# A change to a kernel

A Trainium2 kernel in Tile. Each change is traced through the code before it is run; then its result is given, and at the end why.

## The inputs

From the reference program:

~~~python
D_MODEL = 2048
BATCH = 1
SEQ = 256
DEPTH = 1
GLA_VALUE_WIDTH = D_MODEL // 2
GLA_HEADS = 4
GLA_DV = GLA_VALUE_WIDTH // GLA_HEADS
GLA_DK = GLA_DV // 2
GLA_KEY_WIDTH = GLA_HEADS * GLA_DK
GLA_GATE_RANK = 16
GLA_GATE_NORMALIZER = 16.0
HGRN_WIDTH = D_MODEL // 2
HGRN_EXPAND = 128
HGRN_HEADS = HGRN_WIDTH // HGRN_EXPAND
HGRN_DV = HGRN_WIDTH // HGRN_HEADS
CHUNK = 64
D_FF = 5504
EPS = 1e-6
SPLIT_SIZES = (
    GLA_KEY_WIDTH,
    GLA_KEY_WIDTH,
    GLA_VALUE_WIDTH,
    GLA_VALUE_WIDTH,
    GLA_GATE_RANK,
    HGRN_WIDTH,
    HGRN_WIDTH,
    HGRN_WIDTH,
    HGRN_WIDTH,
    D_MODEL,
    D_MODEL,
)
IN_WIDTH = 2 * GLA_KEY_WIDTH + 2 * GLA_VALUE_WIDTH + GLA_GATE_RANK + 4 * HGRN_WIDTH + 2 * D_MODEL
kernel_name = "hybrid_gla_hgrn2_macaron_sandwich"
_drawn_inputs = setup_inputs
def setup_inputs(seed: int = 0) -> dict:
    key = jax.random.key(seed)
    ks = jax.random.split(key, 24)
    def dense(k, shape, fan_in):
        return jax.random.normal(k, shape, jnp.float32) * (fan_in ** -0.5)
    def gain(k, shape):
        return 1.0 + 0.05 * jax.random.normal(k, shape, jnp.float32)
    return {
        "x": jax.random.normal(ks[0], (BATCH, SEQ, D_MODEL), jnp.float32),
        "ffn1_pre_norm": gain(ks[1], (DEPTH, D_MODEL)),
        "ffn1_w_gate": dense(ks[2], (DEPTH, D_MODEL, D_FF), D_MODEL),
        "ffn1_w_up": dense(ks[3], (DEPTH, D_MODEL, D_FF), D_MODEL),
        "ffn1_w_down": dense(ks[4], (DEPTH, D_FF, D_MODEL), D_FF),
        "ffn1_post_norm": gain(ks[5], (DEPTH, D_MODEL)),
        "mix_pre_norm": gain(ks[6], (DEPTH, D_MODEL)),
        "w_in": dense(ks[7], (DEPTH, D_MODEL, IN_WIDTH), D_MODEL),
        "gla_w_gk_up": dense(ks[8], (DEPTH, GLA_GATE_RANK, GLA_KEY_WIDTH), GLA_GATE_RANK),
        "gla_b_gk": 0.02 * jax.random.normal(ks[9], (DEPTH, GLA_KEY_WIDTH), jnp.float32),
        "gla_norm": gain(ks[10], (DEPTH, GLA_DV)),
        "hgrn_lb_logits": 0.1 * jax.random.normal(ks[11], (DEPTH + 1, HGRN_WIDTH), jnp.float32),
        "hgrn_norm": gain(ks[12], (DEPTH, HGRN_DV)),
        "w_branch_gla": dense(ks[13], (DEPTH, GLA_VALUE_WIDTH, D_MODEL), GLA_VALUE_WIDTH),
        "w_branch_hgrn": dense(ks[14], (DEPTH, HGRN_WIDTH, D_MODEL), HGRN_WIDTH),
        "b_branch_gates": 0.02 * jax.random.normal(ks[15], (DEPTH, 2, D_MODEL), jnp.float32),
        "w_out": dense(ks[16], (DEPTH, D_MODEL, D_MODEL), D_MODEL),
        "mix_post_norm": gain(ks[17], (DEPTH, D_MODEL)),
        "ffn2_pre_norm": gain(ks[18], (DEPTH, D_MODEL)),
        "ffn2_w_gate": dense(ks[19], (DEPTH, D_MODEL, D_FF), D_MODEL),
        "ffn2_w_up": dense(ks[20], (DEPTH, D_MODEL, D_FF), D_MODEL),
        "ffn2_w_down": dense(ks[21], (DEPTH, D_FF, D_MODEL), D_FF),
        "ffn2_post_norm": gain(ks[22], (DEPTH, D_MODEL)),
    }
def setup_inputs(seed=0):
    import zlib
    import numpy as np
    out = dict(_drawn_inputs(seed))
    spreads = {}
    factors = {'gla_b_gk': 8.0, 'hgrn_lb_logits': 8.0, 'b_branch_gates': 8.0, 'ffn2_post_norm': 3.583}
    for name, (base, spread) in spreads.items():
        noise = np.random.default_rng([zlib.crc32(name.encode()), seed]).standard_normal(out[name].shape)
        drawn = base * np.exp(spread * noise) if base else spread * noise
        out[name] = __import__('jax').numpy.asarray(drawn.astype(out[name].dtype))
    for name, factor in factors.items():
        out[name] = (out[name] * factor).astype(out[name].dtype)
    return out
~~~

## The kernel

This version passes the check below. Parts that the changes do not touch are left out, as marked.

~~~python
from contextlib import ExitStack, nullcontext
import concourse.bass as bass
import concourse.tile as tile
from concourse import mybir
from concourse._compat import with_exitstack
F32 = mybir.dt.float32
F32R = mybir.dt.float32r
BF16 = mybir.dt.bfloat16
U8 = mybir.dt.uint8
U16 = mybir.dt.uint16
AF = mybir.ActivationFunctionType
ALU = mybir.AluOpType
AX = mybir.AxisListType
P = 128
D = 2048
NT = 2
KT = D // P
DFF = 5504
FKT = DFF // P
FIRST = DFF // 512 * 512
EPS = 1e-6
CB = 512
GATE_NORMALIZER = 16.0
LEVELS = (1, 2, 4, 8, 16, 32, 64)
TAIL = 4
LINE = 256
RW = 2 * CB
STEPS = ((3, 2, 2, 2), (6, 1, 1, 1))
RING = 5
AHEAD = 3
SUMS = (2, 4, 6)
FOUR = (2, 4, 5, 6)
DSUMS = (3, 7, 11, 15)
DMORE = ((9, 19), (5, 13))
DTAIL = 7
O_GQ, O_GK, O_GV, O_GO, O_CODE = 0, 512, 1024, 2048, 3072
O_HQ, O_HF, O_HI, O_HO, O_ZG, O_ZH = 3088, 4112, 5136, 6160, 7184, 9232
class Side:
    WAITS = "waits"
    def __init__(self):
        self.light, self.heavy, self.due, self.full = [], [], False, False
        self.fast = False
    def _step(self, queue, g):
        try:
            return next(g)
        except StopIteration:
            queue.remove(g)
    def spawn(self, g):
        self.light.append(g)
        self._step(self.light, g)
    def pump(self):
        for g in list(self.light):
            self._step(self.light, g)
        self.due = not self.light if self.fast else len(self.heavy) < 2 or not self.due
        if self.due and not self.full:
            steps = 0
            for g in list(self.heavy):
                steps += self._step(self.heavy, g) != Side.WAITS
                if steps == 2:
                    break
    def flush(self):
        while self.light:
            for g in list(self.light):
                self._step(self.light, g)
    def until(self, ready):
        while not ready():
            self.pump()
@with_exitstack
def kernel_body(ctx: ExitStack, tc: tile.TileContext, a: dict, out: bass.AP):
    nc = tc.nc
    side = Side()
    const = ctx.enter_context(tc.tile_pool(name="const", bufs=1))
    hpool = ctx.enter_context(tc.tile_pool(name="hpool", bufs=1))
    tpool = ctx.enter_context(tc.tile_pool(name="tpool", bufs=1))
    ring = ctx.enter_context(tc.tile_pool(name="ring", bufs=RING))
    rows = ctx.enter_context(tc.tile_pool(name="rows", bufs=3))
    small = ctx.enter_context(tc.tile_pool(name="small", bufs=4))
    work = ctx.enter_context(tc.tile_pool(name="work", bufs=2))
    psum = ctx.enter_context(tc.tile_pool(name="psum", bufs=8, space=bass.MemoryType.PSUM))
    dram = ctx.enter_context(tc.tile_pool(name="dram", bufs=1, space=bass.MemoryType.DRAM))
    uid, last, first_ops = [0], [None], []
    def nm(s):
        uid[0] += 1
        return f"{s}_{uid[0]}"
    def ps_tile(s="ps"):
        return psum.tile([P, CB], F32, tag="ps", name=nm(s))
    h = [[hpool.tile([P, CB], F32, name=f"h{t}_{n}") for n in range(4)] for t in range(NT)]
    away = [[dram.tile([P, CB], F32, name=f"away{t}_{n}") for n in range(4)] for t in range(NT)]
    nhalf = const.tile([P, 4], F32, name="nhalf")
    nc.vector.memset(nhalf, -0.5)
    warm = const.tile([P, 1], F32, name="warm")
    wcols = const.tile([P, 3, KT], F32, name="wcols")
    wcol = wcols[:, 0, :]
    ident = const.tile([P, P], F32, name="ident")
    small.tile([P, 32], F32, tag="fill", name="fill", bufs=1)
    def ring_alloc(w):
        hi, lo = [ring.tile([P, RW], F32R, tag=s, name=nm(s))[:, :2 * w]
                  .rearrange("p (i c) -> p i c", i=2) for s in ("whi", "wlo")]
        return [(hi, lo)]
    def wload(src: bass.AP, w: int, apart=False):
        raw = ring.tile([P, RW], F32, tag="raw", name=nm("raw"))[:, :2 * w].rearrange(
            "p (i c) -> p i c", i=2)
        for i in range(2) if apart else [slice(0, 2)]:
            nc.sync.dma_start(raw[:, i, :], src[:, i, :])
        return raw, apart
    def wchunk(src: bass.AP, w: int, alloc=ring_alloc, raw=None):
        raw, apart = raw or wload(src, w)
        parts = alloc(w)
        if len(parts) == 1:
            hi, lo = parts[0]
            for i in range(2) if apart else [slice(0, 2)]:
                split_into(hi[:, i, :], lo[:, i, :], raw[:, i, :])
            return [(hi[:, i, :], lo[:, i, :]) for i in range(2)]
        for i, (hi, lo) in enumerate(parts):
            split_into(hi, lo, raw[:, i, :])
        return parts
    def split_into(hi, lo, src):
        last[0] = nc.scalar.activation(hi, src, AF.Copy)
        with tc.issue_after(first_ops.pop().ins) if first_ops else nullcontext():
            nc.vector.tensor_tensor(lo, src, hi.bitcast(F32), op=ALU.subtract)
    def mm3(ps, x, w, start, stop):
        (xhi, xlo), (whi, wlo) = x, w
        nc.tensor.matmul(ps, lhsT=xhi, rhs=whi, start=start, stop=False)
        nc.tensor.matmul(ps, lhsT=xlo, rhs=whi, start=False, stop=False)
        nc.tensor.matmul(ps, lhsT=xhi, rhs=wlo, start=False, stop=stop)
    def gemm_block(w_dram, c0, w, lhs, nkt=KT, held=None, raws=(), ready=()):
        raws, ready = list(raws), list(ready)
        nb = -(-w // CB)
        step = 2 // nb
        pss = [[ps_tile(f"mm{t}") for _ in range(nb)] for t in range(NT)]
        def chunk(k0, alloc):
            if ready:
                return ready.pop(0)
            raw = raws.pop(0) if raws else None
            src = w_dram[k0 * P:(k0 + step) * P, c0:c0 + w]
            return wchunk(src.rearrange("(k p) c -> p k c", p=P) if nb == 1 else
                          src.rearrange("p (n c) -> p n c", n=nb), w // nb, alloc, raw)
        def mm(t, k0, parts):
            for i, part in enumerate(parts):
                kt = k0 + i % step
                mm3(pss[t][i // step][:, :w // nb], lhs(t, kt), part, kt == 0, kt == nkt - 1)
# ... lines 142 to 147 left out
        else:
            kept = []
            for i, k0 in enumerate(range(0, nkt, 2)):
                kept.append((k0, chunk(k0, ring_alloc if i < RING else held)))
                mm(0, *kept[-1])
                side.pump()
# ... lines 154 to 158 left out
    def four_sums(a11, a12, a21, a22, d, s2, s3, s4):
        nc.vector.tensor_tensor(d, a22, a21, op=ALU.subtract)
        nc.vector.scalar_tensor_tensor(s2, d, -1.0, a11, op0=ALU.mult, op1=ALU.subtract)
        nc.vector.tensor_tensor(s3, a11, a21, op=ALU.subtract)
        nc.vector.tensor_tensor(s4, a12, s2, op=ALU.add)
    def operand_sums(x, new_part, out, more=True):
        yield
        for units in [SUMS] + [(u,) for u in FOUR if more and u not in SUMS]:
            if units[0] in out:
                continue
            n = len(units)
            us = slice(units[0], units[-1] + 1, units[1] - units[0] if n > 1 else 1)
            ab = row_tile("sums").rearrange("p i c -> p (i c)")[:, :4 * n * P].rearrange(
                "p (t u k) -> p t u k", t=NT, u=n)
# ... lines 173 to 179 left out
            four_sums(*[ab[:, t, :, i * P:(i + 1) * P] for t in range(NT) for i in range(2)],
                      *[s[:, m] for m in range(4)])
            for j, u in enumerate(units):
                yield
                hi, lo = new_part(0), new_part(1)
                split_into(hi, lo, s[:, :, j, :])
                out[u] = hi, lo
    def part_of(sums):
        def part(name, u):
            hi, lo = sums[u]
            i = ("d", "s2", "s3", "s4").index(name)
            return hi[:, i, :], lo[:, i, :]
        return part
    def add(o, x, y, op=ALU.add):
        return nc.vector.tensor_tensor(o, x, y, op=op)
    class Blocks:
        def __init__(self, block, w, lhs, part):
            self.block, self.w, self.lhs, self.part = block, w, lhs, part
            self.c = [[ps_tile(f"c{t}{i}") for i in range(2)] for t in range(NT)]
            self.p, self.begun = {}, set()
        def product(self, key, x, wp, stop=False):
            ps = self.p[key] if key in self.p else self.c[key[0]][key[1]]
            mm3(ps[:, :self.w], x, wp, key not in self.begun, stop)
            self.begun.add(key)
        def plain(self, kts, t, i, parts, stop=False):
            for kt, wp in zip(kts, parts):
                self.product((t, i), self.lhs(t, kt), wp, stop and kt == kts[-1])
        def seven(self, u, end):
            w, k0 = self.w, 2 * u
            ra, rb = [ring.tile([P, RW], F32, tag="raw", name=nm("raw"))[:, :2 * w]
# ... lines 210 to 222 left out
            summed = add(wsum[:, 2, :], rb[:, 0, :], rb[:, 1, :])
            last[0] = nc.scalar.activation(hi[:, 2, :], wsum[:, 2, :], AF.Copy)
            with tc.issue_after(summed.ins):
                add(alo, ra, ahi.bitcast(F32), ALU.subtract)
            add(blo, rb, bhi.bitcast(F32), ALU.subtract)
            add(lo, wsum, hi.bitcast(F32), ALU.subtract)
            first, second, third = [[(part[0][:, i, :], part[1][:, i, :]) for i in range(n)]
                                    for part, n in (((ahi, alo), 2), ((bhi, blo), 2), ((hi, lo), 3))]
            if not self.p:
                for name in ("p1", "p6", "p5", "p7"):
                    self.p[name] = ps_tile(name)
# ... lines 234 to 242 left out
        def share(self):
            w = self.w
            p1, p5, p6, p7 = [self.p[s][:, :w] for s in ("p1", "p5", "p6", "p7")]
            t0, t1 = row_tile("psum"), row_tile("psum")
            r00, ru, r10 = [t0[:, i, :w] for i in range(3)]
            nc.scalar.copy(r00, p1)
            add(ru, r00, p6)
            add(r10, ru, p7)
            add(t1[:, 0:2, :w], t0[:, 1:3, :w], p5.unsqueeze(1).broadcast_to([P, 2, w]))
            self.r = {(0, 0): (r00, ALU.add), (1, 0): (r10, ALU.add),
                      (0, 1): (t1[:, 0, :w], ALU.subtract), (1, 1): (t1[:, 1, :w], ALU.subtract)}
        def close(self, t, i, out=None):
            c = self.c[t][i]
            out = c if out is None else out
            add(out[:, :self.w], c[:, :self.w], *self.r[t, i])
            return out
    def first_of(w_dram, c0, w=CB):
        def chunk(i):
            return wchunk(w_dram[2 * i * P:2 * (i + 1) * P, c0:c0 + w]
                          .rearrange("(k p) c -> p k c", p=P), w)
        return chunk
    def gemm_pair(ws, w, lhs, sums, ready=(), following=(), raws=(), sevens=SUMS,
# ... lines 265 to 269 left out
        def split(i, k0):
            return wchunk(None, w, raw=raws.pop(0)) if raws else first_of(*ws[i], w)(k0 // 2)
        steps = [(u, i) for u in range(nu) if u not in sevens for i in range(2)]
        if late:
            at = range(6, 6 + 2 * len(sevens), 2)
        elif len(sevens) > len(SUMS):
            at = range(3, 3 + 2 * len(sevens), 2)
        else:
# ... lines 278 to 281 left out
        for j, (u, i) in enumerate(steps):
            side.fast = late
            if any(i is None for _, i in steps[j:j + 2]):
                side.full = True
            if i is None:
# ... lines 287 to 289 left out
            parts = ready.pop(0) if ready else split(i, k0)
            if (u, i) == (nu - 1, 0) and sevens:
                ready = [split(1, k0)]
                b.share()
# ... lines 294 to 302 left out
    def row_tile(s, dt=F32):
        return rows.tile([P, 3, CB], dt, tag="row", name=nm(s))
    def load_bcast(t, name, n, after):
        with tc.issue_after(after.ins):
            nc.scalar.dma_start(t, a[name][:, n * CB:(n + 1) * CB].broadcast_to([P, CB]))
    def rstd(ss, n, width, tag):
        v = small.tile([P, width], F32, tag=f"{tag}v", name=nm("v"))
        nc.gpsimd.tensor_scalar(v, ss, 1.0 / n, EPS, op0=ALU.mult, op1=ALU.add)
        r = small.tile([P, width], F32, tag=f"{tag}r", name=nm("r"))
        nc.gpsimd.tensor_tensor(r, v, nhalf[:, :width], op=ALU.pow)
        return r
    def transpose4(dst_ps, src, n=4):
        for i in range(n):
            end = nc.tensor.transpose(dst_ps[:, i * P:(i + 1) * P], src[:, i * P:(i + 1) * P],
                                      ident)
        return end
    def tiles4(x):
        return x.rearrange("p (k c) -> p k c", c=P)
    def new_xT():
        x = [None] * NT, [None] * NT, [0] * NT
        for t in range(NT):
            alloc_xT(x, t)
        return x
    def alloc_xT(x, t):
        for part, s in zip(x, ("xhi", "xlo")):
            part[t] = tpool.tile([P, KT, P], F32R, tag=f"{s}{t}", name=nm(f"{s}{t}"))
    def lhs_of(x):
        def lhs(t, kt):
            side.until(lambda: x[2][t] > kt)
            return x[0][t][:, kt, :], x[1][t][:, kt, :]
        return lhs
    def to_T(x, t, n, src, col=None):
        ps = ps_tile()
        transpose4(ps, src)
        sl = slice(4 * n, 4 * n + 4)
        v = tiles4(ps)
        if col is not None:
            v = tiles4(work.tile([P, CB], F32, tag="tmp", name=nm("u"), bufs=3))
            nc.vector.tensor_tensor(v, tiles4(ps), col[:, sl].unsqueeze(2).broadcast_to([P, 4, P]),
                                    op=ALU.mult)
        split_into(x[0][t][:, sl, :], x[1][t][:, sl, :], v)
        x[2][t] = 4 * n + 4
    def rstd4(ss, scale, tag, eng=nc.gpsimd):
        c = 1.0 / (D * scale * scale)
        v = small.tile([P, 4], F32, tag=f"{tag}v", name=nm("v"))
        nc.gpsimd.tensor_tensor(v[:, 0:1], ss[:, 0:1], ss[:, 1:2], op=ALU.add)
        nc.gpsimd.tensor_tensor(v[:, 1:2], v[:, 0:1], ss[:, 2:3], op=ALU.add)
        nc.gpsimd.tensor_scalar(v[:, 2:3], v[:, 1:2], c, EPS / (scale * scale),
                                op0=ALU.mult, op1=ALU.add)
        eng.tensor_scalar(v[:, 3:4], ss[:, 3:4], c, v[:, 2:3], op0=ALU.mult, op1=ALU.add)
        r = small.tile([P, 1], F32, tag=f"{tag}r", name=nm("r"))
        nc.gpsimd.tensor_tensor(r, v[:, 3:4], nhalf[:, :1], op=ALU.pow)
        return r
    def square(src, ss, n):
        sq = work.tile([P, CB], BF16, tag="sq", name=nm("sq"), bufs=1)
        nc.scalar.activation(sq, src, AF.Square, accum_out=ss[:, n:n + 1])
    def first_norm(x, rs, idling, x_sums):
        ss = [small.tile([P, 4], F32, tag="ss2", name=nm("ss2")) for _ in range(NT)]
# ... lines 361 to 377 left out
        for n, t, steps in ((1, 0, 1), (1, 1, 1), (2, 0, 2), (2, 1, 1), (3, 0, 2), (3, 1, 1)):
            for _ in range(steps):
                yield
            to_T(x, t, n, h[t][n], wcol)
        done = last[0]
        for n in range(4):
            for t in range(NT):
# ... lines 385 to 389 left out
        wrows = work.tile([P, CB], F32, tag="tmp", name="wrows", bufs=3)
# ... lines 391 to 395 left out
        for i in range(2):
            nc.tensor.transpose(tp[:, i * KT:(i + 1) * KT], wrows[:KT, i * P:(i + 1) * P],
                                ident[:KT, :KT])
        nc.vector.tensor_copy(wcols[:, 1:3, :],
                              tp[:, :2 * KT].rearrange("p (i k) -> p i k", i=2))
    def settled(t, acc, ss, scale, pre, nxt, rs):
        r1 = rstd4(ss, scale, "n1", nc.vector if pre is None and t == NT - 1 else nc.gpsimd)
        def settle(n):
            nc.vector.scalar_tensor_tensor(h[t][n], acc[t][n], r1, h[t][n],
                                           op0=ALU.mult, op1=ALU.add)
        if pre is None:
            for n in range(4):
                settle(n)
                eng = nc.sync if n % 2 else nc.scalar
                eng.dma_start(out[t * P:(t + 1) * P, n * CB:(n + 1) * CB], h[t][n])
            return
        ss2 = small.tile([P, 4], F32, tag="ss2", name=nm("ss2"))
        alloc_xT(nxt, t)
        settle(0)
        settle(1)
        for n, steps in enumerate(STEPS[t]):
            for _ in range(steps):
                yield
            to_T(nxt, t, n, h[t][n], pre)
            if n < 2:
                settle(n + 2)
            else:
                for m in (2 * n - 4, 2 * n - 3):
                    square(h[t][m], ss2, m)
        rs[t] = rstd4(ss2, 1.0, f"n2{t}")
    def out_proj(w_dram, nkt, lhs, post, scale, pre, homes, following):
        acc = [[None] * 4 for _ in range(NT)]
        wpost, free = [], []
        nxt, rs, ready = ([None] * NT, [None] * NT, [0] * NT), [None, None], []
        def load(kt, hf, alloc=ring_alloc):
            return wchunk(w_dram[kt * P:(kt + 1) * P, hf * 1024:(hf + 1) * 1024]
                          .rearrange("p (n c) -> p n c", n=2), CB, alloc)
        def mm(t, n, kt, parts):
            if acc[t][n] is None:
                acc[t][n] = ps_tile(f"acc{t}{n}")
            mm3(acc[t][n], lhs(t, kt), parts[n % 2], kt == 0, kt == nkt - 1)
        order = [(kt, hf) for hf in range(2) for kt in range(2)]
        order += [(kt, hf) for kt in range(2, nkt - TAIL) for hf in range(2)]
        for i, (kt, hf) in enumerate(order):
            parts = load(kt, hf)
            if 6 <= i < 10:
                if not free:
                    t3 = row_tile("row")
                    free += [t3[:, j, :] for j in range(3)]
                wpost.append(free.pop(0))
                load_bcast(wpost[-1], post, i - 6, last[0])
            for t in range(NT):
                for n in (2 * hf, 2 * hf + 1):
                    mm(t, n, kt, parts)
            if i == 1:
                side.flush()
        tail = [[(kt, load(kt, hf, homes[hf * TAIL + i]))
                 for i, kt in enumerate(range(nkt - TAIL, nkt))] for hf in range(2)]
        for t in range(NT):
            ss = small.tile([P, 4], F32, tag="ss", name=nm("ss"))
            for n in range(4):
                for i, (kt, parts) in enumerate(tail[n // 2]):
                    mm(t, n, kt, parts)
                    if i == TAIL // 2 - 1:
                        side.pump()
                square(acc[t][n], ss, n)
                nc.vector.tensor_tensor(acc[t][n], acc[t][n], wpost[n], op=ALU.mult)
                if following is not None and t == 0 and n < AHEAD:
                    ready.append(following(n))
                side.pump()
            side.spawn(settled(t, acc, ss, scale, pre, nxt, rs))
        return nxt, rs, ready
    def down_proj(w_dram, nkt, lhs, sums_of, post, pre, wpost, ys, homes, following):
        acc = [[None] * 4 for _ in range(NT)]
        nxt, rs, ready = ([None] * NT, [None] * NT, [0] * NT), [None, None], []
        ss = [small.tile([P, 4], F32, tag="ss", name=nm("ss")) for _ in range(NT)]
        parts = {}
        def split(hf, kt, alloc=ring_alloc):
            return wchunk(w_dram[kt * P:(kt + 1) * P, hf * 1024:(hf + 1) * 1024]
                          .rearrange("p (n c) -> p n c", n=2), CB, alloc)
        def weigh(t, n):
            square(acc[t][n], ss[t], n)
            o = acc[t][n]
            if n < 2:
                o = ys()
            elif at_end(t, n):
                o = tmp()
            nc.vector.tensor_tensor(o, acc[t][n], wpost[n], op=ALU.mult)
            acc[t][n] = o
        def at_end(t, n):
            return pre is None and (t, n) == (NT - 1, 3)
        def tmp():
            return work.tile([P, CB], F32, tag="tmp", name=nm("y"), bufs=3)
        ahead = []
        for hf in range(2):
            lhs_h = lhs()
            b = Blocks(lambda i, kt: w_dram[kt * P:(kt + 1) * P,
                                            (2 * hf + i) * CB:(2 * hf + i + 1) * CB],
                       CB, lhs_h, part_of(parts))
            n = nkt - DTAIL if hf else nkt
            units = sorted(DSUMS + DMORE[hf])
            kt = 0
            while kt < n:
                u = kt // 2
                if kt % 2 == 0 and u + 1 in units and u + 1 not in parts:
                    parts[u + 1] = sums_of(u + 1)
                if u in units:
                    b.seven(u, u == units[-1])
                    kt += 2
                    continue
                chunk = ahead.pop(0) if ahead else split(hf, kt)
                if kt == 2 * units[-1] + 2:
                    ahead = [split(hf, kt + 1)]
                    b.share()
                if not hf and kt in (8, 9, 10, 11):
                    load_bcast(wpost[kt - 8], post, kt - 8, last[0])
                for t in range(NT):
                    for i in range(2):
                        b.plain((kt,), t, i, chunk[i:i + 1], kt == nkt - 1)
                if not hf and kt == 1:
                    side.flush()
                kt += 1
            if not hf:
                ahead = [split(1, kt) for kt in range(2)]
                for t in range(NT):
                    for i in range(2):
                        acc[t][i] = b.close(t, i)
                        weigh(t, i)
        tail = []
        for i, kt in enumerate(range(nkt - DTAIL, nkt)):
            tail.append((kt, split(1, kt, homes[i])))
            lhs_h(0, kt)
        for t in range(NT):
            for n in (2, 3):
                for i, (kt, chunk) in enumerate(tail):
                    b.plain((kt,), t, n - 2, chunk[n - 2:n - 1], kt == nkt - 1)
                    if i % 2:
                        side.pump()
                    if following is not None and t == 0 and i == 3 * (n - 2):
                        ready.append(following(len(ready)))
                acc[t][n] = b.close(t, n - 2, tmp() if at_end(t, n) else None)
                weigh(t, n)
                if following is not None and (t, n) == (0, 2):
                    ready.append(following(len(ready)))
                side.pump()
            side.spawn(settled(t, acc, ss[t], 0.5, pre, nxt, rs))
        return nxt, rs, ready
    def ffn(pre, x, rs, post, pre_next, begin=None, ready=(), then=None):
        with ExitStack() as fctx:
            fwork = fctx.enter_context(tc.tile_pool(name=nm("fwork"), bufs=2, reuse_waits="tile"))
            fpool = fctx.enter_context(tc.tile_pool(name=nm("fpool"), bufs=1, reuse_waits="tile"))
            sums = {}
            def new_part(i):
                s = ("hkhi", "hklo")[i]
                return fwork.tile([P, 2, NT * P], F32R, tag=s, name=nm(s), bufs=4)
            def x_sums():
                return operand_sums(
                    x, lambda i: tiles4(new_part(i).rearrange("p i c -> p (i c)")), sums)
            raws = begin(x_sums) if begin else ()
            def held(w):
                hi, lo = [fpool.tile([P, 2, w], F32R, tag="hT", name=nm("held"), bufs=11)
                          for _ in range(2)]
                return [(hi, lo)]
            xl = lhs_of(x)
            hT = {}
            blocks = [FIRST] + list(range(0, FIRST, CB))
            def finish(t, f0, w, u, s):
                n = w // P
                nc.vector.scalar_tensor_tensor(s[:, :w], u[:, :w], rs[t], s[:, :w],
                                               op0=ALU.mult, op1=ALU.mult)
                yield
                halves = fwork.tile([P, 2 * CB], U16, tag="halves", name=nm("halves"))
                nc.scalar.activation(halves[:, :2 * w].rearrange("p (h f) -> p h f", h=2),
                                     s.bitcast(U16)[:, :2 * w].rearrange("p (f h) -> p h f", h=2),
                                     AF.Copy)
                turned = work.tile([P, 8, P], U16, tag="tmp", name=nm("turned"), bufs=3)
                nc.scalar.dma_start_transpose(turned[:, :2 * n, :], halves[:, :2 * w])
                for _ in range(6):
                    yield
                dst = hT[f0 // CB].bitcast(U16)[:, :n, 2 * t * P:2 * (t + 1) * P]
                src = turned[:, :2 * n, :].rearrange("p (h j) k -> p h j k", h=2)
                nc.scalar.activation(dst.rearrange("p j (k h) -> p h j k", h=2), src, AF.Copy)
            for j, f0 in enumerate(blocks):
                w = min(CB, DFF - f0)
                following = [first_of(a[pre + s], f1) for f1 in blocks[j + 1:j + 2]
                             for s in ("_w_gate", "_w_up")]
                if j or begin:
                    g, u, ready = gemm_pair(
                        [(a[pre + "_w_gate"], f0), (a[pre + "_w_up"], f0)], w, xl, sums, ready,
                        following, () if j else raws, (FOUR if j % 2 else SUMS) if j else ())
                else:
                    g = gemm_block(a[pre + "_w_gate"], f0, w, xl, held=held, ready=ready)
                    ready = ()
                s = []
                for t in range(NT):
                    st = fwork.tile([P, CB], F32, tag="silu", name=nm("silu"))
                    nc.scalar.activation(st[:, :w], g[t][:, :w], AF.Silu, scale=rs[t])
                    s.append(st)
                if not (j or begin):
                    side.spawn(x_sums())
                    u = gemm_block(a[pre + "_w_up"], f0, w, xl)
                hT[f0 // CB] = fpool.tile([P, 4, NT * P], F32, tag="hT", name=nm("hT"), bufs=11)
                for t in range(NT):
                    side.spawn(finish(t, f0, w, u[t], s[t]))
            def lhs():
                parts = {}
                def get(t, kt):
                    g2 = kt // 2
                    if g2 not in parts:
                        n = min(2, FKT - g2 * 2)
                        hi, lo = new_part(0), new_part(1)
                        c = g2 % 2 * 2
                        split_into(hi[:, :n, :], lo[:, :n, :], hT[g2 // 2][:, c:c + n, :])
                        parts[g2] = hi, lo
                    hi, lo = parts[g2]
                    return hi[:, kt % 2, t * P:(t + 1) * P], lo[:, kt % 2, t * P:(t + 1) * P]
                return get
            def in_x(s, dt):
                return tpool.tile([P, 4, CB], dt, tag=s, name=nm("held"))
            wpost = in_x("xlo1", F32)
            def sums_of(u):
                v = hT[u // 2][:, u % 2 * 2:u % 2 * 2 + 2, :]
                f = row_tile("sums")[:, 0, :]
                four_sums(v[:, 0, :P], v[:, 1, :P], v[:, 0, P:], v[:, 1, P:],
                          *[f[:, k * P:(k + 1) * P] for k in range(4)])
                if any(u in more for more in DMORE):
                    hi, lo = [new_part(i).rearrange("p i c -> p (i c)") for i in range(2)]
                elif u != DSUMS[-1]:
                    home = in_x(("xhi0", "xlo0", "xhi1")[DSUMS.index(u)], F32R)
                    hi, lo = home[:, 0, :], home[:, 1, :]
                else:
                    hi, lo = [work.tile([P, CB], F32R, tag="tmp", name=nm("sums"), bufs=3)
                              for _ in range(2)]
                split_into(hi, lo, f)
                return tiles4(hi), tiles4(lo)
            def held_x(w):
                v = in_x("xhi1", F32R)
                return [(v[:, 0:2, :], v[:, 2:4, :])]
            ytags = ["halves", "halves", "silu", "silu"]
            def ys():
                return fwork.tile([P, CB], F32, tag=ytags.pop(), name=nm("y"))
            return down_proj(a[pre + "_w_down"], FKT, lhs, sums_of, post, pre_next,
                             [wpost[:, n, :] for n in range(4)], ys,
                             [held_x] + [ring_alloc] * 2 + [held] * 4, then)
    def mixer(x, rs, ready, following):
        xl = lhs_of(x)
        w_in = a["w_in"]
        with ExitStack() as mctx:
            mp = mctx.enter_context(tc.tile_pool(name="mp", bufs=1, reuse_waits="tile"))
            mp.tile([P, 176], F32, name="mfill")
            b2 = mctx.enter_context(tc.tile_pool(name="b2", bufs=1, reuse_waits="tile"))
            oT, state = {}, {}
            def blk(s, dt=F32):
                return b2.tile([P, CB], dt, tag="b", name=nm(s), bufs=33)
            def held(w):
                return [(blk("held", F32R), blk("held", F32R)) for _ in range(2)]
            q = gemm_block(w_in, O_GQ, CB, xl, held=held, ready=ready)
            masked = len([c for c in LEVELS if c < 32])
            mf, lg = blk("mf"), blk("lg")
            mv = mf[:, :masked * 16].rearrange("p (l c) -> p l c", c=16)
            for r in range(4):
                nc.scalar.dma_start(mv[32 * r:32 * r + 32],
                                    a["c_masks"][:, 32 * r:32 * r + 32, 16 * r:16 * r + 16]
                                    .rearrange("l p c -> p l c"))
            for i in range(2):
                nc.scalar.dma_start(lg[:8, i * P:(i + 1) * P],
                                    a["hgrn_lb_logits"][i].rearrange("(h p) -> h p", p=P))
            nr = mp.tile([3, P], F32, name="nr")
            nc.scalar.dma_start(nr[0:2], a["gla_norm"][0].rearrange("(k p) -> k p", p=P))
            nc.scalar.dma_start(nr[2:3], a["hgrn_norm"])
            gk = mp.tile([17, CB], F32, name="gk")
            nc.scalar.dma_start(gk[0:16, :], a["gla_w_gk_up"])
            nc.scalar.dma_start(gk[16:17, :], a["gla_b_gk"])
            ones = mp.tile([P, P], F32R, name="ones")
            nc.gpsimd.memset(ones.bitcast(F32), 1.0)
            rq = []
            for t in range(NT):
                r = mp.tile([P, 1], F32, name=f"rq{t}")
                nc.vector.tensor_scalar_mul(r, rs[t], float(P) ** -0.5)
                rq.append(r)
            laid = set()
            def mark(*tiles):
                laid.update(id(x) for x in tiles)
            def transposed(src, dst):
                yield
                yield
                tp = ps_tile()
                transpose4(tp, src)
                nc.scalar.copy(dst, tp)
                mark(dst)
            def scaled(ps, sc, s, dst=None):
                dst = dst or blk(s)
                nc.scalar.activation(dst, ps, AF.Copy, scale=sc)
                return dst
            def silu(ps, r, sg):
                nc.scalar.activation(sg, ps, AF.Sigmoid, scale=r)
                nc.vector.scalar_tensor_tensor(sg, ps, r, sg, op0=ALU.mult, op1=ALU.mult)
                return sg
            def spawn_T(srcs, s):
                dsts = []
                for src in srcs:
                    dsts.append(blk(s))
                    side.spawn(transposed(src, dsts[-1]))
                return dsts
            def dots(q, k, d, row=None):
                yield
                yield
                nc.vector.tensor_tensor(k, q, k, op=ALU.mult)
                if row is not None:
                    nc.vector.tensor_tensor(k, k, row(), op=ALU.mult)
                nc.vector.tensor_reduce(d, tiles4(k), AX.X, ALU.add)
                mark(d)
            def spawn_dots(qs, ks, s, row=None):
                ds = [mp.tile([P, 4], F32, name=f"{s}{t}") for t in range(NT)]
                for q, k, d in zip(qs, ks, ds):
                    side.spawn(dots(q, k, d, row))
                return ds
            def attention(t, qT, kT, fT, d, vs, gates, dv, br, b0):
                while not all(id(x) in laid for x in (qT, kT, fT, d)):
                    yield Side.WAITS
                own = mp.tile([P, 4 * 32], F32, tag="own", name=nm("own"), bufs=2)
                for i in range(4):
                    nc.scalar.activation(own[:, i * 32:(i + 1) * 32], diag, AF.Copy,
                                         scale=d[:, i:i + 1])
                nc.vector.tensor_tensor(qT, qT, fT, op=ALU.mult)
                yield
                tot, totals, at = fT, blk("tot"), 0
                for lv, c in enumerate(LEVELS):
                    def halves(x):
                        v = x.rearrange("p (b s c) -> p b s c", s=2, c=c)
                        return v[:, :, 0, :], v[:, :, 1, :]
# ... lines 727 to 744 left out
                    t0, t1 = tv[:, :, 0:1], tv[:, :, 1:2]
                    last = c == LEVELS[-1]
                    if not last or t == 0:
                        k0, _ = halves(kT)
                        nc.vector.tensor_tensor(k0, k0, t1.broadcast_to([P, nb, c]), op=ALU.mult)
                    if not last or t == 1:
                        _, q1 = halves(qT)
                        nc.vector.tensor_tensor(q1, q1, t0.broadcast_to([P, nb, c]), op=ALU.mult)
# ... lines 753 to 757 left out
                    else:
# ... lines 759 to 765 left out
                        for r0 in range(0, P, 2 * c):
                            nc.scalar.copy(
                                tiles4(sc)[r0:r0 + c, :, r0 + c:r0 + 2 * c],
                                ps[r0:r0 + c, :4 * c].rearrange("p (h c) -> p h c", c=c))
                    if not last:
                        tot = totals[:, at:at + nb]
                        at += nb
# ... lines 773 to 782 left out
                for b in range(nb):
                    while (t == 1 and (br, b0 + b) not in state) or b >= min(len(vs), len(gates)):
                        yield Side.WAITS
                    o = ps_tile()
# ... lines 787 to 805 left out
                    ss = small.tile([P, hpb], F32, tag="oss", name=nm("oss"))
# ... lines 807 to 828 left out
            def o_lhs(br):
                def lhs(t, kt):
                    hi, lo = oT[br, t, kt // 4]
                    return hi[:, kt % 4, :], lo[:, kt % 4, :]
                return lhs
            def branch_bias(row, n):
                bt = blk("sz") if row else h[0][n]
                nc.scalar.dma_start(
                    bt, a["b_branch_gates"][row:row + 1, n * CB:(n + 1) * CB].broadcast_to([P, CB]))
                return bt
            def branch_gate(z, bt, s=None):
                sz = [bt, s or blk("sz")]
                for t in (1, 0):
                    nc.vector.scalar_tensor_tensor(sz[t], z[t], rs[t], bt, op0=ALU.mult, op1=ALU.add)
                    nc.scalar.activation(sz[t], sz[t], AF.Sigmoid)
                return sz
            def gla_decays(code, fT):
# ... lines 846 to 858 left out
                for g in range(2):
                    y = ps_tile()
                    for j in range(2):
                        i = 2 * g + j
                        nc.tensor.matmul(y[:, j * 256:(j + 1) * 256], lhsT=gk[:, i * P:(i + 1) * P],
                                         rhs=ct[0:17, :NT * P], start=True, stop=True)
                    ys.append(y)
                es, ms = [blk("e") for _ in range(2)], [blk("m") for _ in range(2)]
                for y, e in zip(ys, es):
# ... lines 868 to 887 left out
            def hgrn_gates(y, t, g, fT, kT):
                yield
                tp = ps_tile()
                transpose4(tp, y)
                nc.scalar.activation(fT, tp, AF.Sigmoid)
                nc.scalar.activation(kT, tp, AF.Sigmoid, scale=-1.0)
                for i in range(4):
                    sl, hd = slice(i * P, (i + 1) * P), slice(4 * g + i, 4 * g + i + 1)
                    nc.scalar.activation(kT[:, sl], kT[:, sl], AF.Copy, scale=lc[:, hd])
                    nc.scalar.activation(fT[:, sl], fT[:, sl], AF.Identity, scale=lc[:, hd],
                                         bias=lb[:, hd])
                mark(fT, kT)
            lc_rows = {}
            def lc_row(g):
# ... lines 902 to 913 left out
                nc.scalar.copy(lc_rows[g], ps)
            def new_part(i):
                return tiles4(blk("xs", F32R))
            def cols(c0):
                return first_of(w_in, c0)
            def two(c0, c1, ready, *following, late=False):
                four = len(sums) > len(SUMS) and c1 != O_ZH + 3 * CB
                return gemm_pair([(w_in, c0), (w_in, c1)], CB, xl, sums, ready, following,
                                 sevens=FOUR if four else SUMS, late=late)
# ... lines 923 to 925 left out
            sums = {}
            side.spawn(operand_sums(x, new_part, sums, False))
            hq0 = gemm_block(w_in, O_CODE, 16 + CB, xl)
            side.spawn(gla_decays([hq0[t][0] for t in range(NT)], fT))
# ... lines 930 to 934 left out
            diag = mp.tile([P, 32], F32, name="diag")
            for r0 in range(0, P, 32):
                nc.vector.tensor_copy(diag[r0:r0 + 32, :], ident[r0:r0 + 32, r0:r0 + 32])
            masks = mp.tile([P, masked, 4, 16], U8, name="masks")
# ... lines 939 to 944 left out
            ncol = mp.tile([P, 3], F32, name="ncol")
            nc.vector.tensor_copy(ncol, tp[:, 16:19])
            norms = {"g": ncol[:, 0:2], "h": ncol[:, 2:3]}
            lb = mp.tile([P, 8], F32, name="lb")
            lc = mp.tile([P, 8], F32, name="lc")
            lm = mp.tile([P, 8], F32, name="lm")
# ... lines 951 to 962 left out
            def attend(qT, kT, fT, dd, dv, br, b0):
                vs, gates = [], []
                for t in range(NT):
                    side.heavy.append(attention(t, qT[t], kT[t], fT[t], dd[t], vs, gates, dv, br, b0))
                return vs, gates
            for t in range(NT):
# ... lines 969 to 974 left out
            vs, gates = attend(qT, kT, fT, dd, 256, "g", 0)
            vs.append([scaled(v[t], rs[t], "v") for t in range(NT)])
            v, go, ready = two(O_GV + CB, O_GO, ready, cols(O_GO + CB), cols(O_HF))
            vs.append([scaled(v[t], rs[t], "v") for t in range(NT)])
            gates.append([silu(go[t], rs[t], h[t][len(gates)]) for t in range(NT)])
            go, f, ready = two(O_GO + CB, O_HF, ready, cols(O_HI), cols(O_HO), late=True)
            gates.append([silu(go[t], rs[t], h[t][len(gates)]) for t in range(NT)])
            def hgrn(g, qs, qT, f):
                fT, kT = [blk("hfT") for _ in range(NT)], [blk("hkT") for _ in range(NT)]
                ys, ks = [scaled(f[t], rs[t], "y") for t in range(NT)], []
                for t in range(NT):
                    side.spawn(hgrn_gates(ys[t], t, g, fT[t], kT[t]))
                    ks.append(blk("hk"))
                    nc.scalar.activation(ks[t], ys[t], AF.Sigmoid, scale=-1.0)
                dd = spawn_dots(qs, ks, f"hd{g}", lambda g=g: lc_rows[g])
                return attend(qT, kT, fT, dd, P, "h", g)
            def values(v, g):
                return [scaled(v[t], rs[t], "hv", None if g else h[t][2]) for t in range(NT)]
            def gates_of(go, g):
                return [silu(go[t], rs[t], blk("ho") if g else h[t][3])
                        for t in range(NT)]
            vs, gates = hgrn(0, hqs, hqT, f)
            side.spawn(lc_row(1))
            v, go, ready = two(O_HI, O_HO, ready, cols(O_HQ + CB), cols(O_HF + CB), late=True)
            vs.append(values(v, 0))
            gates.append(gates_of(go, 0))
            q, f, ready = two(O_HQ + CB, O_HF + CB, ready, cols(O_HI + CB), cols(O_HO + CB), late=True)
            hqs = [silu(q[t], rs[t], blk("hq")) for t in range(NT)]
            vs, gates = hgrn(1, hqs, spawn_T(hqs, "hqT"), f)
            v, go, ready = two(O_HI + CB, O_HO + CB, ready, cols(O_ZG), cols(O_ZG + CB), late=True)
            vs.append(values(v, 1))
            gates.append(gates_of(go, 1))
            def branch_gla(n, sz, ready=()):
                b = gemm_block(a["w_branch_gla"], n * CB, CB, o_lhs("g"), nkt=8, ready=ready)
                for t in range(NT):
                    nc.vector.tensor_tensor(sz[t], b[t], sz[t], op=ALU.mult)
                return sz
            ms = []
            def two_gates(row, off, n, ready, *following, late=False):
                bts = [branch_bias(row, n + i) for i in range(2)]
                *zs, ready = two(off + n * CB, off + (n + 1) * CB, ready, *following, late=late)
                return [branch_gate(zs[i], bts[i], None if row else h[1][n + i])
                        for i in range(2)], ready
            def done(br):
                side.until(lambda: all((br, t, b) in oT for t in range(NT)
                                       for b in range(2 if br == "g" else 1)))
            done("g")
            szs, ready = two_gates(0, O_ZG, 0, ready, first_of(a["w_branch_gla"], 0), late=True)
            side.spawn(operand_sums(x, new_part, sums))
            for n in range(2):
                ms.append(branch_gla(n, szs[n], ready))
                ready = ()
            done("h")
            szs, ready = two_gates(0, O_ZG, 2, (), first_of(a["w_branch_gla"], 2 * CB))
            ms.append(branch_gla(2, szs[0], ready))
            ms.append(branch_gla(3, szs[1]))
            szs, ready = two_gates(1, O_ZH, 0, (), cols(O_ZH + 2 * CB), cols(O_ZH + 3 * CB))
            sz, ready = two_gates(1, O_ZH, 2, ready, first_of(a["w_branch_hgrn"], 0))
            szs += sz
            mT = new_xT()
            def merge(t, n, b):
                s, m = szs[n][t], ms[n][t]
                nc.vector.tensor_tensor(s, b, s, op=ALU.mult)
                nc.vector.tensor_tensor(s, m, s, op=ALU.add)
                yield
                to_T(mT, t, n, s)
                nc.scalar.dma_start(m, away[t][n])
            side.until(lambda: not side.heavy)
            for n in range(4):
                b = gemm_block(a["w_branch_hgrn"], n * CB, CB, o_lhs("h"), nkt=8, ready=ready)
# ... lines 1045 to 1049 left out
    wrow = work.tile([P, CB], F32, tag="tmp", name="wrow", bufs=3)[:KT, :P]
# ... lines 1051 to 1054 left out
    def begin(x_sums):
        raws = []
        def load_h(*tns):
            for t, n in tns:
                nc.sync.dma_start(h[t][n], a["x"][t * P:(t + 1) * P, n * CB:(n + 1) * CB])
        def load_w(*ics):
            for i, c in ics:
                raws.append(wload(a[("ffn1_w_gate", "ffn1_w_up")[i]]
                                  [2 * c * P:2 * (c + 1) * P, FIRST:]
                                  .rearrange("(k p) c -> p k c", p=P), DFF - FIRST,
                                  apart=not (i or c)))
        load_h((0, 0))
        load_w((0, 0))
# ... lines 1068 to 1074 left out
        idle = work.tile([P, CB], F32R, tag="tmp", name="idle", bufs=3)
        nc.gpsimd.memset(idle.bitcast(F32), 0.0)
        ps = ps_tile()
        def idling(n):
            for _ in range(n):
                nc.tensor.matmul(ps, lhsT=idle[:, :P], rhs=idle, start=True, stop=True)
        idling(9)
        tp = ps_tile()
        nc.tensor.transpose(tp[:, :KT], wrow, ident[:KT, :KT])
        first_ops.append(nc.vector.tensor_copy(wcol, tp[:, :KT]))
        side.spawn(first_norm(x, rs, idling, x_sums))
        return raws
# ... lines 1087 to 1091 left out
_ROWS = ["ffn1_pre_norm", "ffn1_post_norm", "mix_pre_norm", "gla_b_gk", "gla_norm", "hgrn_norm",
         "mix_post_norm", "ffn2_pre_norm", "ffn2_post_norm", "hgrn_lb_logits"]
_MATS = ["x", "ffn1_w_gate", "ffn1_w_up", "ffn1_w_down", "w_in", "gla_w_gk_up", "w_branch_gla",
         "w_branch_hgrn", "b_branch_gates", "w_out", "ffn2_w_gate", "ffn2_w_up", "ffn2_w_down"]
def _constants():
    import numpy as np
    i = np.arange(P)
    masks = []
    for c in [c for c in LEVELS if c < 32]:
        right = i[i % (2 * c) >= c]
        masks.append(np.equal.outer(i // (2 * c), right // (2 * c)) & (i % (2 * c) < c)[:, None])
    return {"c_ident": np.eye(P, dtype=np.float32), "c_masks": np.stack(masks).astype(np.float32)}
def kernel(**inputs):
# ... lines 1105 to 1117 left out
    for name, v in given.items():
        arrays[f"in_{name}_dram"] = v
        args[name] = nc.dram_tensor(f"in_{name}_dram", v.shape, _mybir.dt.from_np(v.dtype),
                                    kind="ExternalInput").ap()
    shape = tuple(inputs["x"].shape)
    o = nc.dram_tensor("out_0_dram", shape[1:], _mybir.dt.from_np(_np.dtype("float32")),
# ... lines 1124 to 1129 left out
~~~

## The check

Each version is built for the chip and then run in the instruction-level simulator with its race detector on. The run must end, and the outputs must be finite and agree with the reference within bounds. A version can fail by a data race, a semaphore race, a deadlock, NaN or inf, wrong values, a read of memory that it has not written, or a refusal by the build. The simulator fills memory that was never written with NaN and refuses most reads of bytes that still belong to an earlier tile. Tile gives a tile its slot at its first write; tiles of one tag take their slots in the order in which the code first writes them, while other ready work may be reordered; a deadlock over slots is found when the kernel is built.

## Change 1, to the kernel above

~~~diff
--- before.py
+++ after.py
@@ -30,8 +30,7 @@
 AHEAD = 3
 SUMS = (2, 4, 6)
 FOUR = (2, 4, 5, 6)
-DSUMS = (3, 7, 11, 15)
-DMORE = ((9, 19), (5, 13))
+DSUMS = (3, 5, 7, 9, 11, 13, 15)
 DTAIL = 7
 O_GQ, O_GK, O_GV, O_GO, O_CODE = 0, 512, 1024, 2048, 3072
 O_HQ, O_HF, O_HI, O_HO, O_ZG, O_ZH = 3088, 4112, 5136, 6160, 7184, 9232
@@ -493,7 +492,7 @@
                                             (2 * hf + i) * CB:(2 * hf + i + 1) * CB],
                        CB, lhs_h, part_of(parts))
             n = nkt - DTAIL if hf else nkt
-            units = sorted(DSUMS + DMORE[hf])
+            units = DSUMS
             kt = 0
             while kt < n:
                 u = kt // 2
@@ -612,17 +611,17 @@
                 return get
             def in_x(s, dt):
                 return tpool.tile([P, 4, CB], dt, tag=s, name=nm("held"))
-            wpost = in_x("xlo1", F32)
+            wpost, homes = in_x("xlo1", F32), []
             def sums_of(u):
                 v = hT[u // 2][:, u % 2 * 2:u % 2 * 2 + 2, :]
                 f = row_tile("sums")[:, 0, :]
                 four_sums(v[:, 0, :P], v[:, 1, :P], v[:, 0, P:], v[:, 1, P:],
                           *[f[:, k * P:(k + 1) * P] for k in range(4)])
-                if any(u in more for more in DMORE):
-                    hi, lo = [new_part(i).rearrange("p i c -> p (i c)") for i in range(2)]
-                elif u != DSUMS[-1]:
-                    home = in_x(("xhi0", "xlo0", "xhi1")[DSUMS.index(u)], F32R)
-                    hi, lo = home[:, 0, :], home[:, 1, :]
+                i = DSUMS.index(u)
+                if i % 2 == 0 and i < 6:
+                    homes.append(in_x(("xhi0", "xlo0", "xhi1")[i // 2], F32R))
+                if i < 6:
+                    hi, lo = [homes[-1][:, 2 * (i % 2) + k, :] for k in range(2)]
                 else:
                     hi, lo = [work.tile([P, CB], F32R, tag="tmp", name=nm("sums"), bufs=3)
                               for _ in range(2)]
~~~

### Trace

1. Hunks in the order of the diff.
 - Constants: `DSUMS` becomes `(3, 5, 7, 9, 11, 13, 15)` and `DMORE` goes. This sets which pairs of k-tiles in `down_proj` take the seven-product path.
 - `units = DSUMS`: both halves now use the same seven units. It was 3, 7, 9, 11, 15, 19 in half 0 and 3, 5, 7, 11, 13, 15 in half 1.
 - `wpost, homes = in_x("xlo1", F32), []`: a new Python list in `ffn`, and the same tile on tag `xlo1`.
 - `sums_of`: six units are packed two to a tile on tags `xhi0`, `xlo0`, `xhi1`; unit 15 stays on tag `tmp`; `new_part` (tags `hkhi`, `hklo`) is no longer used here.

2. Do the indices of the packed homes fit? `i = DSUMS.index(u)` gives 0 to 6 for units 3 to 15. For u=3, i=0: a new `xhi0` tile, rows 0 and 1. For u=5, i=1: `homes[-1]` is the same tile, rows 2 and 3. For u=7 and 9 it is `xlo0`, for u=11 and 13 `xhi1`, with the same row pairs. Each row is CB = 512 floats, and four sums of 128 fill it. The tile `[P, 4, CB]` is 8 KiB per partition, and `alloc_xT` puts `[P, KT, P]`, 16*128*4 = 8 KiB, on the same tags. No two units share a row.

3. Is the appended tile always the right one? `parts` is created before the `hf` loop and `u + 1 not in parts` guards the call, so `sums_of` runs once per unit, in half 0, at u = 2, 4, ..., 14. The order is therefore 3, 5, 7, ..., and `homes[-1]` is the tile that the preceding even index appended. The parameter `homes` of `down_proj` is another name in another scope.

4. Are the operands in bounds? For u=3, `hT[1][:, 2:4, :]`; for u=9, `hT[4][:, 2:4, :]`; for u=15, `hT[7][:, 2:4, :]`. `hT` has entries 0 to 10 and each of these is a full block of four. The subtractions and activations run on VectorE and ScalarE over SBUF, as `four_sums` and `split_into` are written; no PSUM operand or new engine appears.

5. Could the new lifetimes of the homes block a slot? The `xhi1` tile now serves units 11 and 13, last read in half 1 at kt = 26. `held_x` asks for `xhi1` again for the tail at kt = 36, later in the code. `alloc_xT(nxt, 0)` needs `xhi0` and `xlo0` only in `settled`, spawned after the tail's products for t=0; units 3 to 9 were last read by kt = 19 of half 1. `tmp` still gives two of its three slots to unit 15. The slots of `hkhi` and `hklo` are under less demand than before. No waiting cycle shows in these lines.

6. Half 0's control flow, by hand. kt=0 to 3: plain. kt=4: u=2, `parts[3] = sums_of(3)`, then plain kt=4 and 5. kt=6: u=3 is in `units`, so `b.seven(3, False)`, `kt += 2`, `continue`. kt=8: u=4, `parts[5]` is made, plain. kt=9: plain. kt=10: u=5, now in `units`, so `b.seven(5, False)`, kt becomes 12, `continue`. The loop goes on in this way to kt=30, where u=15 ends with `end` true. kt=32 equals `2 * units[-1] + 2`, so `ahead = [split(hf, 33)]` and `b.share()`; kt=33 to 42 are plain.

7. Does the earlier `share` in half 0 hurt? It keeps two of the three `row` slots (`t0`, `t1`) from kt=32 until `b.close`. After kt=32 no unit remains, so neither `sums_of` nor `seven` is called in that half. The body of `seven` is partly left out, so how it uses its buffers is not fully visible, but it does not run in this window.

8. Which statements sit below the `continue` and depend on a particular kt? There are three. `if kt == 2 * units[-1] + 2` is reached at 32. `if not hf and kt == 1: side.flush()` is reached at 1. The third is `if not hf and kt in (8, 9, 10, 11): load_bcast(wpost[kt - 8], post, kt - 8, last[0])`. Step 6 shows that the plain path reaches 8 and 9, but never 10 or 11: at kt=10 the branch `if u in units` takes unit 5 and jumps to 12. Before the change unit 5 belonged only to half 1, `DMORE[1]`, where the load is switched off by `not hf`. So `wpost[2]` and `wpost[3]` now get no `load_bcast`.

9. Does anything else fill those two rows? `wpost` is `[wpost[:, n, :] for n in range(4)]` over the `in_x("xlo1", F32)` tile made in `ffn`. The only printed writer is the `load_bcast` of step 8, which covers rows 0 and 1. Half 1 cannot make up for it, because `not hf` is false there. The next tile on `xlo1` comes from `alloc_xT(nxt, 1)`, a different tile and later.

10. Who reads them? In the tail `for n in (2, 3)` ends with `weigh(t, n)`, which issues `nc.vector.tensor_tensor(o, acc[t][n], wpost[n], op=ALU.mult)`. With n=2 this reads row 2 of the `wpost` tile, with n=3 row 3, both for t=0 and t=1. `weigh` on columns 0 and 1 after half 0 is sound: rows 0 and 1 were loaded.

11. What lies in those bytes? The `wpost` tile takes the `xlo1` slot at its first write, the DMA at kt=8. The slot's previous tenant is the low part of the transposed `x` for t=1, 8 KiB, its k-tiles 8 to 15 written by `to_T`. Rows 2 and 3 are bytes 4096 to 8191 of the slot and were last written under that earlier tile. The read therefore touches bytes that still belong to another tile. If it were allowed, the result would be finite and wrong, since a rounding remainder would stand in for the post-norm gain.

12. Is this dependent on the schedule? No: the missing DMAs are fixed by the Python loop, and `ffn` calls the same `down_proj` for every feed-forward layer, so the first one already meets it. Is there an earlier fault? Steps 2 to 7 found none. The forecast is a refused read at the first `weigh(0, 2)`, in half 1's tail, on `wpost[2]`: bytes that were not written under that tile. Wrong values would be only the consequence if such a read were let through.

Verdict before the run: it reads memory that it has not written, or goes out of bounds (chance of passing: 3 in 100).

### Result

The version read memory that it had not written, or went out of bounds.

~~~text
RuntimeError: Attempt to read data for sbuf tensor held_860_4105 (id: 783) accessed memory that's potentially conflicting with
  - xlo1_4_110 (line 327, id: 22)
~~~

## Trying a fix

Step 8 found it: `held_860_4105` is the `wpost` tile on tag `xlo1`, and `xlo1_4_110` is the earlier tenant of step 11. A repair must load rows 2 and 3 at k-tiles the plain path reaches; 12 and 13 keep unit 5.

~~~diff
--- before.py
+++ after.py
@@ -507,6 +507,7 @@
                     ahead = [split(hf, kt + 1)]
                     b.share()
-                if not hf and kt in (8, 9, 10, 11):
-                    load_bcast(wpost[kt - 8], post, kt - 8, last[0])
+                if not hf and kt in (8, 9, 12, 13):
+                    c = (8, 9, 12, 13).index(kt)
+                    load_bcast(wpost[c], post, c, last[0])
                 for t in range(NT):
                     for i in range(2):
~~~

Units 5 and 7 cover k-tiles 10, 11, 14 and 15, so half 0 takes the plain path at 8, 9, 12 and 13, and all four rows are loaded before the first `weigh`. No tile is added and the first write stays at 8. What remains is a second fault hidden by the first: a slot wait around the packed homes, the left-out body of `seven`, or rounding from seven units per half. None shows in the printed lines. Chance of passing: 87 in 100.

The patched version passed the check.

The pass confirms that the patch cures the fault: half 0 now loads all four rows of `wpost` before `weigh` reads them (not run on a chip). It gives up no part of the change; the packed homes and the seven units per half stay, and the risks named in the forecast did not show in the simulator. Two of the loads are merely issued at later k-tiles. No other place needs mending in the printed lines. The "must" of the try is too strong: loads placed above the `continue`, at values that `kt` takes, would also fill the rows (not run). Nor could the first fault have hidden a deadlock over the slots of the packed homes: such a deadlock is found when the kernel is built, and the first version got past the build.

## Why change 1 failed

The rule is that each row `weigh` multiplies by must be written under its own tile before it is read, and a load below the `continue` that is keyed to a k-tile is issued only if the plain path reaches that k-tile. It comes from `down_proj`, where `load_bcast` stands below the `continue` of the seven-product branch.

Before the change, half 0's units were 3, 7, 9, 11, 15 and 19, which left kt=10 and 11 plain. By the code, a chip would multiply by stale remainders and give wrong values (not run).

The trace in hindsight. The forecast was right, and steps 8 to 11 decided it. One count is off: step 8 finds three statements below the `continue` that depend on a particular kt, but the stop flag `kt == nkt - 1` passed to `b.plain` is a fourth; half 0 still reaches it at kt=42, so the verdict stands. The pass of the patched version agrees with steps 2, 3 and 5 for the simulator, since the packed homes and their slots are unchanged there. The message does not name the refused row; that it is row 2, at `weigh(0, 2)`, remains likely.

To carry over. When a change alters the set of loop indices that take a `continue` branch, check every statement below it that is keyed to particular index values, and confirm that each value still reaches it or that its work is done elsewhere.
